# A change to a kernel

A Trainium2 kernel in raw Bass. Each change is traced through the code before it is run; then its result is given, and at the end why.

## The inputs

From the reference program:

~~~python
D_MODEL = 1024
BATCH = 1
SEQ = 512
DEPTH = 1
N_META = 16
HEAD_DIM = 64
SWA_Q_HEADS = D_MODEL // (2 * HEAD_DIM)
SWA_KV_HEADS = max(SWA_Q_HEADS // 4, 1)
SWA_GROUP = SWA_Q_HEADS // SWA_KV_HEADS
FOX_HEADS = D_MODEL // (2 * HEAD_DIM)
SWA_Q_W = SWA_Q_HEADS * HEAD_DIM
SWA_KV_W = SWA_KV_HEADS * HEAD_DIM
FOX_W = FOX_HEADS * HEAD_DIM
D_MIX = SWA_Q_W + FOX_W
OFF_QA = SWA_Q_W
OFF_KA = OFF_QA + SWA_KV_W
OFF_VA = OFF_KA + SWA_KV_W
OFF_QB = OFF_VA + FOX_W
OFF_KB = OFF_QB + FOX_W
OFF_VB = OFF_KB + FOX_W
D_PROJ = OFF_VB + FOX_HEADS
WINDOW = 128
BLOCK = 128
N_BUCKETS = 32
MAX_DISTANCE = 128
D_FF = -(-8 * D_MODEL // (3 * 256)) * 256
EPS = 1e-6
NEG_INF = -1e30
CHUNK = 64
A_HEADS = 8
A_DK = 128
A_DV = 128
A_QK = A_HEADS * A_DK
A_V = A_HEADS * A_DV
CONV_W = 4
CONV_CH = 2 * A_QK + A_V
B_HEADS = 8
B_DK = 128
B_DV = 128
B_K = B_HEADS * B_DK
B_V = B_HEADS * B_DV
IN_SPLITS = (A_QK, A_QK, A_V, A_HEADS, A_HEADS, A_V, B_K, B_V, B_K, B_V, D_MODEL, D_MODEL)
def setup_inputs(seed=0):
    out = dict(first_inputs(seed))
    for name, value in second_inputs(seed + 1).items():
        if name != "x":
            out[name + "_2"] = value
    return out
def setup_inputs(seed=0):
    import zlib
    import numpy as np
    out = dict(_drawn_inputs(seed))
    spreads = {}
    factors = {'sinks': 8.0,
     'norm1_2': 4.811,
     'a_onorm_2': 19.729,
     'b_lower_bound_2': 31.036,
     'b_onorm_2': 64.0,
     'norm2_2': 30.224,
     'final_norm_2': 8.08}
    for name, (base, spread) in spreads.items():
        noise = np.random.default_rng([zlib.crc32(name.encode()), seed]).standard_normal(out[name].shape)
        drawn = base * np.exp(spread * noise) if base else spread * noise
        out[name] = jnp.asarray(drawn.astype(out[name].dtype))
    for name, factor in factors.items():
        out[name] = (out[name] * factor).astype(out[name].dtype)
    return out
~~~

## The kernel

This version passes the check below. Parts that the changes do not touch are left out, as marked.

~~~python
from contextlib import ExitStack
import numpy as np
import concourse.bass as bass
from concourse import mybir
F32 = mybir.dt.float32
F32R = mybir.dt.float32r
I32 = mybir.dt.int32
U32 = mybir.dt.uint32
ALU = mybir.AluOpType
ACT = mybir.ActivationFunctionType
AX = mybir.AxisListType.X
P = 128
D = 1024
DT = D // P
META = 16
SEQ = 512
L = META + SEQ
HL = L // 2
TT = SEQ // P
HD = 64
H = 8
KV = 2
WIN = 128
# ... lines 24 to 37 left out
UV = 8
PARTS = 4
PART = PAIRS // PARTS
NPARTS = TT * PARTS
RING = 4
PAIR = 2
# ... lines 44 to 54 left out
FIRST_OF = {}
# ... lines 56 to 68 left out
TOE = 1024
# ... lines 70 to 78 left out
def build(nc, xT, weights, params, consts, placing, toeplitz, sinks, keys, final_norm, experts, out):
    with ExitStack() as ctx:
        def sb(name, shape, dt=F32):
            return ctx.enter_context(nc.sbuf_tensor(name, shape, dt))
        def sem(name):
            return ctx.enter_context(nc.semaphore(name))
# ... lines 85 to 87 left out
        ps = ctx.enter_context(nc.psum_tensor("ps", [P, 8, 512], F32))
        def second_names(*spans):
            tensors, at = [], 0
            with ExitStack() as given_back:
                for name, first, tiles, width in spans:
                    if first > at:
                        given_back.enter_context(nc.sbuf_tensor("up_to_" + name, [P, first - at], F32R))
                    tensors.append(given_back.enter_context(nc.sbuf_tensor(name, [P, tiles, width], F32R)))
                    at = first + tiles * width
            return tensors
        at_hi = RING * D
        at_n = at_hi + PAIR * D
        at_arena = at_n + DT * L
        ring_r, w_hi, n_hi, *slots_r = second_names(
            ("ring_r", 0, RING * DT, P), ("w_hi", at_hi, PAIR * DT, P), ("n_hi", at_n, DT, L),
# ... lines 103 to 109 stand in the diff
        w_hi_f = sb("w_hi_f", [P, PAIR, DT, P])
        n_all = sb("n_all", [P, DT, L])
        arena = sb("arena", [P, 8 * DT * SEQ])
        con = sb("con", [P, CONST_W])
# ... lines 114 to 116 left out
        small = sb("small", [P, 64])
# ... lines 118 to 123 left out
        ident, ones, causal = const("ident"), const("ones"), const("causal")
        level_mask = const("level").rearrange("p (l i) -> p l i", i=P)
        sel = const("sel").rearrange("p (h i) -> p h i", i=P)
# ... lines 127 to 130 left out
        slot = DT * SEQ
        flat_h = h_all[:, :, :].rearrange("p k t -> p (k t)")
        def region(at, *shape):
            n = int(np.prod(shape))
            v = arena[:, at:at + n] if at < 8 * slot else flat_h[:, at - 8 * slot:at - 8 * slot + n]
            if len(shape) == 2:
                v = v.rearrange("p (a b) -> p a b", b=shape[1])
            if len(shape) == 3:
                v = v.rearrange("p (a b c) -> p a b c", b=shape[1], c=shape[2])
# ... lines 140 to 166 stand in the diff
        assert (DT + 2 * FT) * L <= 8 * slot - DT * L
        def tokens(n):
            return region(B[n], DT, SEQ)
        def parts(n):
            return slots_r[n][:, :, :]
        def blocks(n):
            return region(B[n], TT, H, P)
        rows = region(B[6], SEQ)
# ... lines 175 to 189 left out
        hi_ready = sem("hi_ready")
        w_ready = sem("w_ready")
# ... lines 192 to 195 left out
        evac = sem("evac")
# ... lines 197 to 210 left out
        scores_taken = sem("scores_taken")
        logits_ready = sem("logits_ready")
        exp_done = sem("exp_done")
        probs_ready = sem("probs_ready")
        probsT_ready = sem("probsT_ready")
# ... lines 216 to 221 stand in the diff
        conv_done = sem("conv_done")
        silu_done = sem("silu_done")
        s = {name: sem(name) for name in (
# ... lines 225 to 230 left out
            "dots", "gelu", "diag", "v_used", "y_ready", "y_act", "y_out", "stored")}
        uv_in = [sem(f"uv_in{i}") for i in range(UV)]
        block = ctx.enter_context(nc.Block())
# ... lines 234 to 252 stand in the diff
        qpk = region(at, 2 * PH, SEQ); at += 2 * PH * SEQ
        fin_g = region(at, D); at += D
        diag = region(at, UV, P); at += UV * P
# ... lines 256 to 274 left out
        def _(sp):
# ... lines 276 to 289 left out
            sp.wait_ge(s["stored"], 16 * TT)
        @block.tensor
        def _(pe):
            mm, tr = nc.tensor.matmul, nc.tensor.transpose
# ... lines 294 to 299 left out
            def banks():
                n = count["evac"]
                count["evac"] += 1
                if n >= 3:
                    pe.wait_ge(evac, n - 2)
# ... lines 305 to 309 left out
            def project(tiles, src, width, fresh=False, after=None):
                for n in range(tiles):
# ... lines 312 to 315 left out
                    for half in range(halves):
                        cs = slice(half * hw, half * hw + hw)
                        for k in range(DT):
                            if fresh and n == 0 and half == 0:
                                count["norm"] += 1
                                pe.wait_ge(norm_ready, count["norm"])
                            last = three(ps[:, b + half, 0:hw], [p[:, k, :] for p in w], [x[:, k, cs] for x in src],
                                         k == 0, k == DT - 1)
# ... lines 324 to 330 stand in the diff
                    pe.wait_ge(evac, at if meta or n == 0 else at - 1)
                    b = 0 if meta else 4 * (n % 2)
                    for c in range(PAIR):
                        w = [p.rearrange("p (k a) b -> p k (a b)", a=PAIR) for p in take()]
                        groups = [(ps[:, b + t, 0:256], slice(META * meta + t * P, META * meta + (t + 1) * P)) for t in range(TT)]
                        if meta:
                            groups.append((ps[0:META, 6 + n % 2, 0:256], slice(0, META)))
                        for out_, cs in groups:
                            for k in range(DT // PAIR):
# ... lines 340 to 345 stand in the diff
                pe.wait_ge(sq_ready, count["sq"])
                width = src.shape[-1]
                halves = 2 if width > 512 else 1
                hw = width // halves
                for half in range(halves):
                    last = mm(ps[:, 6 + half, 0:hw], ones, src[:, k, half * hw:half * hw + hw],
# ... lines 352 to 357 left out
            def sums_behind(src):
                def after(n):
                    if n >= 2:
                        sum_tile(src, n - 2)
                    if n == DT - 1:
                        sum_tile(src, n - 1)
                        sum_tile(src, n)
# ... lines 365 to 371 left out
            pe.wait_ge(evac, 1)
            count["evac"] = 1
            def forget_logits(n):
                if n:
                    return
                for half in range(2):
                    for k in range(DT):
                        last = mm(ps[0:H, 6 + half, 0:HL], w_f[:, k, :], full1[:, k, half * HL:half * HL + HL],
                                  start=(k == 0), stop=(k == DT - 1))
# ... lines 381 to 387 stand in the diff
            flat_m = bias_mr.rearrange("p t h m -> p (t h m)")
            for j in range(4):
                mm(ps[:, j, :], flip, flat_w[:, j * 512:j * 512 + 512], start=True, stop=True)
            mm(ps[:, 4, :], flip, flat_m[:, P:5 * P], start=True, stop=True)
            mm(ps[0:META, 5, 0:P], flip[0:META, P - META:P], flat_m[0:META, 0:P], start=True, stop=True
# ... lines 393 to 432 stand in the diff
                    scores(n)
                if 2 <= n < len(ITEMS) + 2:
                    turn(n - 2)
# ... lines 436 to 438 left out
            project(8, (n_hi, mix1_lo), L, True, sums_behind(y1_squares))
# ... lines 440 to 443 left out
            c0 = count["chunk"]
            with pe.Fori(0, FT // 2) as i:
                for j in range(4):
                    w = w_hi[:, (c0 + j) % PAIR], ring_r[:, (c0 + j) % RING]
                    pe.wait_ge(w_ready, i * 4 + (c0 + j + 1))
# ... lines 449 to 501 left out
            for which in range(3):
                src = (rowE, rowG, rows)[which]
                for hd in range(H):
                    if bc >= 4:
                        pe.wait_ge(s["bc_taken"], bc - 3)
                    mm(ps[:, bc % 4, :], sel[0:H, hd, :], src[0:H, :], start=True, stop=True).then_inc(s["bc_ready"], 1)
# ... lines 508 to 718 left out
        def _(act):
            fn = nc.scalar.activation
            count = {"chunk": 0, "sumsq": 0, "link": 0, "full": 0, "h": 0}
            def link(ins):
                count["link"] += 1
                ins.then_inc(act_link, 1)
                act.wait_ge(act_link, count["link"])
            def upper(n):
                act.wait_ge(chunk_in[n % RING], 16 * (n // RING + 1))
                if n >= PAIR:
                    act.wait_ge(chunk_done, n - PAIR + 1)
                fn(w_hi[:, n % PAIR], ring[:, n % RING], ACT.Copy).then_inc(hi_ready, 1)
# ... lines 731 to 735 left out
            def split(full, hi, wait=True):
# ... lines 737 to 739 left out
                fn(hi, full, ACT.Copy).then_inc(xhi_ready, 1)
            def low_parts_back(n):
                act.wait_ge(low_moved, low_parts_moved(n))
                for k in range(DT):
                    fn(parts(n)[:, k, :], tokens(n)[:, k, :], ACT.Copy).then_inc(norm_ready, 1)
            def square(dst, src):
                fn(dst, src, ACT.Square).then_inc(sq_ready, 1)
# ... lines 747 to 751 left out
            def inverse_root(width, rstd=rstd):
# ... lines 753 to 756 left out
                link(fn(rstd[:, 0:width].rearrange("p (a b) -> p a b", b=hw), ps[:, 6:6 + halves, 0:hw], ACT.Ln,
                        scale=1.0 / D, bias=small[:, 0:1]))
                fn(rstd[:, 0:width], rstd[:, 0:width], ACT.Exp, scale=-0.5).then_inc(rstd_ready, 1)
            def bank_of(name, n):
                return 2 * ((TILE[name] + n) % 3)
            def two(name, n):
                b = bank_of(name, n)
                return ps[:, b:b + 2, 0:HL]
            def view2(x):
                return x.rearrange("p (a b) -> p a b", b=HL)
# ... lines 767 to 770 left out
            act.dma_start(toe_c, toeplitz).then_inc(consts_in, 16)
            act.dma_start(h_all[:, :, :], xT.rearrange("(k p) t -> p k t", p=P)).then_inc(consts_in, 16)
            act.dma_start(sink, sinks.partition_broadcast(P)).then_inc(consts_in, 16)
# ... lines 774 to 780 left out
            fn(toe_r[0:H, :].rearrange("p (a b) -> p a b", b=512), ps[0:H, 0:2, :], ACT.Copy).then_inc(evac, 1)
            act.wait_ge(evac, 1)
            act.dma_start(scratch.ap(), toe_r[0:H, :]).then_inc(toe_out, 16)
            act.wait_ge(toe_out, 16)
            act.dma_start(bias_wr, bass.AP(scratch, 0, [[1, P], [TOE, H], [1, 2 * WIN]])).then_inc(bias_in, 16)
            for t in range(TT + 1):
                q0 = 0 if t == 0 else META + P * (t - 1)
                qn = META if t == 0 else P
# ... lines 789 to 791 left out
            for k in range(DT):
                split(full1[:, k, :], n_hi[:, k, :])
            act.wait_ge(f_ready, 1)
            fn(f_row[0:H, :].rearrange("p (a b) -> p a b", b=HL), ps[0:H, 6:8, 0:HL], ACT.Identity,
               bias=param("b_forget")[0:H, :]).then_inc(f_act, 1)
            act.wait_ge(f_dve, 1)
            link(fn(f_abs[0:H, :], f_abs[0:H, :], ACT.Exp, scale=-1.0))
# ... lines 799 to 806 stand in the diff
                tile()
                w = min(256, 640 - n * 256)
                fn(v1[0:META, 0, n * 256:n * 256 + w], ps[0:META, 6 + n % 2, 0:w], ACT.Copy)
                fn(v1[:, 1:5, n * 256:n * 256 + w], ps[:, 0:4, 0:w],
                   ACT.Copy).then_inc(evac, 1)
            act.wait_ge(toe_ready, 2)
            fn(bias_w.rearrange("p (a c) k -> p a (c k)", c=2), ps[:, 0:4, :], ACT.Copy)
            fn(bias_m[:, 1:5].rearrange("p t h m -> p (t h m)"), ps[:, 4, :], ACT.Copy)
# ... lines 815 to 841 stand in the diff
                if 2 <= n < len(ITEMS) + 2:
                    take_turned(n - 2)
                if n >= 3:
                    take_mixed(n - 3)
            meet(act, 3)
            for k in range(DT):
                split(mix1[:, k, :], n_hi[:, k, :], False)
            for n in range(8):
                tile()
                square(view2(y1_squares[:, n, :]), two("out1", n))
                fn(view2(y1[:, n, :]), two("out1", n), ACT.Copy).then_inc(evac, 1)
# ... lines 853 to 858 left out
            c0 = count["chunk"]
            def upper_ahead(i, j):
                act.wait_ge(chunk_in[(c0 + j + 2) % RING], (i + ((c0 + j + 2) // RING + 1)) * 16)
                act.wait_ge(chunk_done, i * 4 + (c0 + j + 1))
                fn(w_hi[:, (c0 + j) % PAIR], ring[:, (c0 + j + 2) % RING], ACT.Copy).then_inc(hi_ready, 1)
            with act.Fori(0, FT // 2) as i:
                for j in range(2):
                    upper_ahead(i, 2 * j)
                    act.wait_ge(ff_done, i * 2 + (j + 1))
                    fn(view2(gtmp[:, j, :]), ps[:, 4 * j:4 * j + 2, 0:HL], ACT.Silu).then_inc(gated, 1)
# ... lines 869 to 871 left out
            for n in range(DT):
# ... lines 873 to 875 left out
                fn(view2(y1[:, n, :]), two("down", n), ACT.Copy).then_inc(evac, 1)
# ... lines 877 to 879 left out
            act.dma_start(h_rest.ap(), h_all[:, :, META:L]).then_inc(h_moved, 16)
# ... lines 881 to 888 left out
            fn(rowX[0:H, :], ps[0:H, 7, :], ACT.Identity, bias=param("dt_bias")[0:H, :]).then_inc(s["row_act"], 1)
# ... lines 890 to 892 left out
            for n in range(25):
                if n < 24:
# ... lines 895 to 897 left out
                    fn(cx[:, n % 2, 3:3 + SEQ], ps[:, bank_of("a_q", n), :], ACT.Copy).then_inc(evac, 1)
# ... lines 899 to 903 left out
            def head_norms(quads, source, scale):
                nonlocal norm_quads
                base = norm_quads
                def sq(q):
                    if q >= 2:
                        act.wait_ge(s["l2_done"], base + q - 1)
# ... lines 910 to 912 left out
                for q in range(quads):
                    act.wait_ge(s["l2_sum"], base + q + 1)
                    r = normr[:, 4 * (q % 2):4 * (q % 2) + 4, :]
                    link(fn(r, ps[:, 4 * (q % 2):4 * (q % 2) + 4, :], ACT.Ln, scale=scale, bias=small[:, 0:1]))
                    fn(r, r, ACT.Exp, scale=-0.5).then_inc(s["l2_rstd"], 1)
# ... lines 918 to 926 left out
            fn(small[0:H, 4:5], param("a_log")[0:H, :], ACT.Exp).then_inc(s["row_act"], 1)
            act.wait_ge(s["row_dve"], 3)
            fn(rowE[0:H, :], rowG[0:H, :], ACT.Exp)
            fn(rows[64:64 + H, :], rowX[0:H, :], ACT.Exp).then_inc(s["row_act"], 1)
            act.wait_ge(s["rowT_ready"], 1)
            fn(rowT[:, :, :], ps[:, 0, :].rearrange("p (t r) -> p t r", r=P), ACT.Copy).then_inc(s["rowT_taken"], 1)
# ... lines 933 to 937 left out
            for t in range(TT):
                fn(DEC[:, t], DEC[:, t], ACT.Exp).then_inc(s["dec_exp"], 1)
# ... lines 940 to 942 left out
            for g in range(8):
                act.wait_ge(s["tr_ready"], g + 1)
                for j in range(4):
                    hd = 4 * (g % 2) + j
                    last = fn(VB[:, g // 2, hd, :], ps[:, g % 2, j * P:(j + 1) * P], ACT.Copy,
                              scale=rowT[:, g // 2, hd:hd + 1])
                last.then_inc(s["tr_taken"], 1)
            for g in range(8):
                act.wait_ge(s["tr_ready"], 8 + g + 1)
                for j in range(4):
                    hd = 4 * (g % 2) + j
                    fn(KG[:, g // 2, hd, :], ps[:, g % 2, j * P:(j + 1) * P], ACT.Copy,
                       scale=rowT[:, g // 2, 32 + hd:33 + hd])
                    last = fn(KD[:, g // 2, hd, :], ps[:, g % 2, j * P:(j + 1) * P], ACT.Copy,
                              scale=rowT[:, g // 2, 64 + hd:65 + hd])
# ... lines 958 to 1040 left out
            for g in range(8):
                act.wait_ge(s["tr_ready"], 24 + g + 1)
                fn(quad(KD2, g), bank(4 + g % 2), ACT.Copy).then_inc(s["tr_taken"], 1)
            act.wait_ge(s["hb_dve"], 2)
            fn(glast[:, :, :], BC[:, :, C - 1:SEQ:C], ACT.Exp)
            fn(E, BC, ACT.Exp).then_inc(s["lev_exp"], 1)
            meet(act, 18)
            act.dma_start(h_all[:, :, META:L], h_rest.ap()).then_inc(h_moved, 16)
# ... lines 1049 to 1061 left out
            for n in range(8):
                tile()
                act.wait_ge(evac, TILE["out2"] + n + 1)
                square(n_all[:, n, META:L], h_all[:, n, META:L])
            act.dma_start(sk, keys.rearrange("p (n k) -> p n k", k=NKEYS)).then_inc(keys_in, 16)
            meet(act, 23)
            inverse_root(SEQ, rstd2)
            def gate_exp(n):
                act.wait_ge(s["gate_in"], n + 1)
                gt = gates[:, n // PARTS, (n % PARTS) * PART:(n % PARTS + 1) * PART]
                fn(gt, gt, ACT.Exp).then_inc(s["gate_exp"], 1)
            for k in range(DT):
                split(tokens(2)[:, k, :], hi2[:, k, :])
            for n in range(16):
                tile()
                fn(qpk[:, n, :], ps[:, bank_of("pq", n), :], ACT.Copy).then_inc(evac, 1)
# ... lines 1078 to 1084 left out
            def tok_copy(t):
                act.wait_ge(s["tok_mm"], t + 1)
                for half in range(2):
                    fn(h2tok[t][:, half * 512:half * 512 + 512], ps[:, 4 + half, :], ACT.Copy).then_inc(s["tok_out"], 1)
            for t in range(TT):
                tok_copy(t)
            for n in range(NPARTS):
# ... lines 1092 to 1098 left out
                if n % PARTS == PARTS - 1:
# ... lines 1100 to 1102 left out
                    link(fn(squares, ps[:, 2 * (t % 2):2 * (t % 2) + 2, :].rearrange("p a b -> p (a b)"), ACT.Square,
                            accum_out=small[:, 40:41]))
                    link(fn(small[:, 41:42], small[:, 40:41], ACT.Ln, scale=1.0 / D, bias=small[:, 0:1]))
                    fn(small[:, 42:43], small[:, 41:42], ACT.Exp, scale=-0.5).then_inc(s["y_act"], 1)
        @block.vector
        def _(dve):
            v = nc.vector
            count = {"link": 0, "rstd": 0, "gated": 0, "xhi": 0}
            def link(ins):
                count["link"] += 1
                ins.then_inc(dve_link, 1)
                dve.wait_ge(dve_link, count["link"])
# ... lines 1115 to 1143 left out
            normalise(full1, h_all, param("ln_pre_mix"), L, n_hi, low1)
            dve.wait_ge(f_act, 1)
            v.scalar_tensor_tensor(f_abs[0:H, :], f_row[0:H, :], -1.0, f_row[0:H, :], ALU.mult, ALU.max
                                   ).then_inc(f_dve, 1)
            dve.wait_ge(f_act, 2)
            link(v.scalar_tensor_tensor(f_row[0:H, :], f_row[0:H, :], 0.0, f_abs[0:H, :], ALU.min, ALU.subtract))
# ... lines 1150 to 1199 stand in the diff
            add_normed(y1, param("ln_post_mix"), L)
            meet(dve, 4)
            normalise(y1, h_all, param("ln_pre_ffn"), L, n_hi, low1)
            v.memset(small[:, 6:7], 0.0).then_inc(ff_done, 2)
            c0 = FIRST_OF["gate_up"]
            with dve.Fori(0, FT // 2) as i:
                for j in range(2):
                    dve.wait_ge(gated, i * 2 + (j + 1))
                    dve.wait_ge(chunk_done, i * 4 + (c0 + 2 * j + 2))
# ... lines 1209 to 1225 left out
            for n in range(24):
                dve.wait_ge(evac, TILE["a_q"] + n + 1)
# ... lines 1228 to 1259 left out
            v.tensor_scalar(rows[96:96 + H, :], rowG[0:H, :], -1.0, None, ALU.mult).then_inc(s["row_dve"], 1)
            dve.wait_ge(s["row_act"], 3)
            v.tensor_tensor(rows[32:32 + H, :], rows[0:H, :], rowE[0:H, :], ALU.mult).then_inc(s["row_dve"], 1)
# ... lines 1263 to 1277 left out
            v.memset(small[0:H, 5:6], 0.0).then_inc(s["dec_ready"], 1)
# ... lines 1279 to 1301 left out
            X, XT = blocks(1), blocks(2)
# ... lines 1303 to 1385 left out
            def join(u):
                lv, half = u // 2, u % 2
# ... lines 1388 to 1441 left out
            for n in range(8):
                v.tensor_tensor(OBt[:, n, :], OBt[:, n, :], gate("b_gate", n), ALU.mult).then_inc(evac, 1)
# ... lines 1444 to 1447 left out
            for n in range(8):
                g_ = gate("g_b", n)
                link(v.tensor_tensor(g_, YA[:, n, :], g_, ALU.mult))
                v.tensor_tensor(MX[:, n, :], MX[:, n, :], g_, ALU.add).then_inc(evac, 1)
# ... lines 1452 to 1456 left out
            for n in range(8):
                dve.wait_ge(chunk_done, FIRST_OF["out2"] + n + 1)
                v.tensor_tensor(hx[:, n, :], hx[:, n, :], ps[:, 2 * ((TILE["out2"] + n) % 3), :], ALU.add).then_inc(evac, 1)
# ... lines 1460 to 1482 left out
            def best_pairs(n):
                t, part = n // PARTS, n % PARTS
                cols = slice(part * PART, (part + 1) * PART)
# ... lines 1486 to 1517 left out
                v.tensor_copy(idxu[:, t, cols], e_hl[:, 0, :]).then_inc(s["idx_ready"], 1)
                link(v.tensor_tensor(gt, gt, gsum[:, :].unsqueeze(2).to_broadcast([P, 2, TOPK]), ALU.mult))
            def scale_out(t):
# ... lines 1521 to 1523 left out
                v.scalar_tensor_tensor(outb, ps[:, 2 * (t % 2):2 * (t % 2) + 2, :].rearrange("p a b -> p (a b)"),
                                       small[:, 42:43], fin_g, ALU.mult, ALU.mult).then_inc(s["y_out"], 1)
# ... lines 1526 to 1529 left out
            for n in range(NPARTS):
# ... lines 1531 to 1533 left out
                for loop in range(2):
                    first = (n * PART + loop * PART // 2) // UV
                    with dve.Fori(0, PART // UV // 2) as i:
                        for g in range(UV // 2):
                            for sl in (2 * g, 2 * g + 1):
                                dve.wait_ge(uv_in[sl], (i + (first + 1)) * 16)
                                last = v.scalar_tensor_tensor(uv[:, sl, 0:D], uv[:, sl, 0:D], 1.0, h2tok[t], ALU.mult, ALU.mult,
                                                              accum_out=hdot[:, sl:sl + 1])
                            last.then_inc(s["dots"], 1)
                            dve.wait_ge(s["gelu"], i * (UV // 2) + (UV // 2 * first + g + 1))
# ... lines 1544 to 1548 left out
                        (best_keys, best_pairs)[loop](n + 2)
                if part == 0 and t >= 1:
                    scale_out(t - 1)
            scale_out(TT - 1)
# ... lines 1553 to 1558 stand in the diff
                                 ).then_inc(w_ready, 1)
            levels_at = FIRST_OF["b_gate"]
            with pool.Fori(0, levels_at // RING) as i:
                for j in range(RING):
# ... lines 1563 to 1566 left out
            for u in range(2 * len(LEVELS)):
                hs = slice(4 * (u % 2), 4 * (u % 2) + 4)
                pool.wait_ge(s["lev_exp"], u + 1)
                if u >= 2:
                    pool.wait_ge(s["lev_mm"], TT * (u + 1))
                g_.tensor_tensor(QL[:, hs, :], QB[:, hs, :], E[:, hs, :], ALU.mult).then_inc(s["lev_q"], 1)
# ... lines 1573 to 1580 left out
            for n in range(TT * PAIRS):
                if n % PART == 0:
                    pool.wait_ge(s["idx_ready"], n // PART + 1)
                if n == UV // 2:
                    pool.wait_ge(s["tok_mm"], TT)
# ... lines 1586 to 1593 left out
    def put(name, value, rows=P):
# ... lines 1595 to 1601 left out
    same = j // C == i // C
# ... lines 1603 to 1623 left out
def weight_stream(w_in, w_out, w_gate_up, w_down, w_in2, branch_a, branch_b, w_out2, w_pq):
    def chunks(w, cols=None):
# ... lines 1626 to 1628 left out
    heads = [4 * half + m for m in range(4) for half in range(2)]
# ... lines 1630 to 1636 left out
    rows = np.concatenate([head_cols, np.arange(q, 2 * q)])
# ... lines 1638 to 1654 left out
def small_parameters(w):
# ... lines 1656 to 1660 left out
    cols = lambda x: x.reshape(-1, P).T
    for name, src in (("ln_pre_mix", "ln_pre_mix"), ("ln_post_mix", "ln_post_mix"), ("ln_pre_ffn", "ln_pre_ffn"),
                      ("ln_post_ffn", "ln_post_ffn"), ("norm1", "norm1_2"), ("norm2", "norm2_2"),
                      ("a_onorm", "a_onorm_2"), ("b_onorm", "b_onorm_2")):
# ... lines 1665 to 1701 left out
~~~

## The check

Each version is built for the chip and then run in the instruction-level simulator with its race detector on. The run must end, and the outputs must be finite and agree with the reference within bounds. A version can fail by a data race, a semaphore race, a deadlock, NaN or inf, wrong values, a read of memory that it has not written, or a refusal by the build. The simulator fills memory that was never written with NaN and refuses most reads of bytes that still belong to an earlier tile.

## Change 1, to the kernel above

~~~diff
--- before.py
+++ after.py
@@ -103,7 +103,7 @@
             *[(f"slot{n}_r", at_arena + n * DT * SEQ, DT, SEQ) for n in range(8)])
         ring_r = ring_r[:, :, :].rearrange("p (c k) m -> p c k m", k=DT)
         w_hi = w_hi[:, :, :].rearrange("p (c k) m -> p c k m", k=DT)
-        mix1_lo, low1 = second_names(("mix1_lo", at_arena + 13 * L + 5 * 640, DT, L),
+        mix1_lo, low1 = second_names(("mix1_lo", at_arena + 18 * L + 5 * 640, DT, L),
                                      ("low1", at_arena + 8 * DT * SEQ - DT * L, DT, L))
         ff_lo, ff_hi = second_names(("ff_lo", at_arena + DT * L, FT, L), ("ff_hi", at_arena + (DT + FT) * L, FT, L))
         ring = sb("ring", [P, RING, DT, P])
@@ -140,27 +140,27 @@
             return v
         B = [at * slot for at in range(9)]
         at = 0
-        qk1 = region(at, 13, L); at += 13 * L
+        q1 = region(at, 8, L); at += 8 * L
+        k1 = region(at, 5, 2 * L).rearrange("p t (s c) -> p t s c", s=2); at += 10 * L
         v1 = region(at, 5, 640); at += 5 * 640
+        at_mix = at
         mix1 = region(at, DT, L); at += DT * L
         bias_wr = region(at - DT * L, H, 2 * WIN)
         bias_mr = region(at - DT * L + H * 2 * WIN, 5, H, META)
         bias_w = region(at, H, 2 * WIN); at += H * 2 * WIN
         bias_m = region(at, 5, H, META); at += 5 * H * META
-        logit = region(at, 2, L + 2); at += 2 * (L + 2)
-        prob = region(at, 4, L + 2); at += 4 * (L + 2)
-        probT = region(at, 2, 5 * P); at += 2 * 5 * P
-        toe_c = region(at, TOE); at += TOE
-        toe_r = region(at, TOE); at += TOE
-        f_row = region(at, L); at += L
-        f_abs = region(at, L); at += L
-        negcum = region(at, L); at += L
-        ones_row = region(at, L); at += L
+        f_row, f_abs, negcum, ones_row = (region(at + i * L, L) for i in range(4))
+        toe_c, toe_r = region(at, TOE), region(at + 4 * L, TOE)
+        prob = region(at, 3, 2 * (L + 2)).rearrange("p n (s c) -> p n s c", s=2); at += 6 * (L + 2)
         sink = region(at, H); at += H
         rstd = region(at, L); at += L
+        full1 = region(at, DT, L)
+        neg = region(at, H, L); at += H * L
+        assert at <= 8 * slot - DT * L
+        logit = region(at, 2, 2 * (L + 2)).rearrange("p n (s c) -> p n s c", s=2); at += 4 * (L + 2)
+        probT = region(at, 2, 5, 2 * P).rearrange("p n t (s q) -> p n t s q", s=2); at += 4 * 5 * P
+        assert at <= 8 * slot
         rstd2 = region(B[4] + slot // 2, SEQ)
-        assert at <= 8 * slot - DT * L
-        full1 = region(13 * L + 5 * 640 + DT * L + 512, DT, L)
         y1_squares = region(8 * slot - DT * L, DT, L)
         y1 = region(0, DT, L)
         ff = region(DT * L, FT, L)
@@ -216,6 +216,9 @@
         probsT_taken = sem("probsT_taken")
         mixed = sem("mixed")
         mixed_taken = sem("mixed_taken")
+        keys_zeroed = sem("keys_zeroed")
+        neg_ready = sem("neg_ready")
+        neg_taken = sem("neg_taken")
         gated = sem("gated")
         ff_done = sem("ff_done")
         conv_in = sem("conv_in")
@@ -234,19 +237,19 @@
         def meet(eng, n):
             eng.drain().then_inc(phase, 1)
             eng.wait_ge(phase, 3 * n)
-        ITEMS = [(tt, kind, hd) for tt in range(TT + 1) for kind in range(2) for hd in range(H)]
+        ITEMS = [(tt, kind, pair) for tt in range(TT + 1) for pair in range(4) for kind in range(2)]
         def item(n):
-            tt, kind, hd = ITEMS[n]
+            tt, kind, pair = ITEMS[n]
             q0, qn = (0, META) if tt == 0 else (META + P * (tt - 1), P)
-            tiles = [0] if tt == 0 else [0] + ([tt - 1] if kind == 0 and tt > 1 else
-                                               list(range(1, tt)) if kind == 1 else []) + [tt]
-            segs, col = [], 0
-            for t in tiles:
-                k0, kn = (0, META) if t == 0 else (META + P * (t - 1), P)
-                segs.append((t, k0, kn, col))
-                col += kn
-            half, tile = (hd // 4, hd % 4) if kind == 0 else (hd % 2, hd // 2)
-            return tt, kind, hd, q0, qn, segs, col, slice(HD * half, HD * half + HD), tile
+            first = max(1, tt - 1) if kind == 0 else 1
+            tiles = [(t, META + P * (t - 1)) for t in range(first, tt + 1)]
+            keys = k1[:, 0] if kind == 0 else k1[:, 1 + pair]
+            heads = slice(pair, pair + 5, 4) if kind == 0 else slice(2 * pair, 2 * pair + 2)
+            return tt, kind, pair, q0, qn, tiles, P * len(tiles), q1[:, pair + 4 * kind, q0:q0 + qn], keys, heads
+        FIRST = META + 3 * P
+        def stat(base, n, rows, head=None):
+            at = base + 2 * (n % 4)
+            return small[0:rows, at:at + 2] if head is None else small[0:rows, at + head:at + head + 1]
         uv = region(0, UV, 2 * D)
         at = UV * 2 * D
         sk = region(at, 2 * PH, NKEYS); at += 2 * PH * NKEYS
@@ -324,7 +327,7 @@
                     last.then_inc(chunk_done, 1)
                     if after:
                         after(n)
-            def token_major(tiles, src, meta):
+            def token_major(tiles, src, meta, after=None):
                 for n in range(tiles):
                     at = count["evac"]
                     count["evac"] += 1
@@ -340,6 +343,8 @@
                                 last = three(out_, [x[:, c * DT // PAIR + k, cs] for x in src], [p[:, k, :] for p in w],
                                              c == 0 and k == 0, c == PAIR - 1 and k == DT // PAIR - 1)
                         last.then_inc(chunk_done, 1)
+                        if after:
+                            after(PAIR * n + c)
                 pe.wait_ge(evac, count["evac"])
             def sum_tile(src, k):
                 count["sq"] += 1
@@ -381,7 +386,19 @@
                 last.then_inc(f_ready, 1)
             project(13, (n_hi, low1), L, True, forget_logits)
             meet(pe, 1)
-            token_major(3, (n_hi, low1), True)
+            def spread_negcum(n):
+                for u in ((0, 1), (2, 3), (4,), (5,), (6,), (7, 8))[n]:
+                    if u >= 2:
+                        pe.wait_ge(neg_taken, u - 1)
+                    if u < H:
+                        last = mm(ps[:, 4 + u % 2, :], sel[0:H, u, :], negcum[0:H, META:L], start=True, stop=True)
+                    else:
+                        for hd in range(H):
+                            last = mm(ps[:, 4, hd * META:(hd + 1) * META], sel[0:H, hd, :], negcum[0:H, 0:META],
+                                      start=True, stop=True)
+                    last.then_inc(neg_ready, 1)
+            token_major(3, (n_hi, low1), True, spread_negcum)
+            pe.wait_ge(neg_taken, H + 1)
             pe.wait_ge(bias_in, 16 * (TT + 2))
             flip = const("flip")
             flat_w = bias_wr.rearrange("p h k -> p (h k)")
@@ -393,40 +410,46 @@
                ).then_inc(toe_ready, 1)
             meet(pe, 2)
             def scores(n):
-                tt, kind, hd, q0, qn, segs, cols, rws, tile = item(n)
+                tt, kind, pair, q0, qn, tiles, real, q, keys, heads = item(n)
+                p = n % 2
                 if n >= 2:
                     pe.wait_ge(scores_taken, n - 1)
-                q = qk1[rws, tile + (0 if kind == 0 else 5), q0:q0 + qn]
-                b = 2 * (n % 2)
-                if kind == 0:
-                    runs = [(0, META, 0)] + ([(segs[1][1], cols - META, META)] if tt else [])
-                    for k0, kn, c0 in runs:
-                        last = mm(ps[0:qn, b, c0:c0 + kn], q, qk1[rws, 4, k0:k0 + kn], start=True, stop=True)
+                cols = META + real
+                if kind == 0 and tt > 2:
+                    spans = [(2 * p, 0, 0, META), (2 * p, META, tiles[0][1], real)]
                 else:
-                    for k0 in range(0, cols, 512):
-                        kn = min(512, cols - k0)
-                        mm(ps[0:qn, b + k0 // 512, 0:kn], q, qk1[rws, 9 + tile, k0:k0 + kn], start=True, stop=False)
-                        last = mm(ps[0:qn, b + k0 // 512, 0:kn], sel[0:H, hd, 0:qn], negcum[0:H, k0:k0 + kn],
-                                  start=False, stop=True)
+                    spans = [(2 * p, 0, 0, min(cols, FIRST))] + ([(6, 0, FIRST, P)] if cols > FIRST else [])
+                for h in range(2):
+                    for b, c0, k0, kn in spans:
+                        out_ = ps[0:qn, b + h, c0:c0 + kn] if b < 6 else ps[0:qn, 6, P * h:P * h + P]
+                        diagonal = kind == 1 and k0 + kn == cols
+                        last = mm(out_, q, keys[:, h, k0:k0 + kn], start=True, stop=not diagonal)
+                        if diagonal:
+                            last = mm(out_[:, kn - qn:kn], ident[0:qn, 0:qn], causal[0:qn, 0:qn], start=False, stop=True)
                 last.then_inc(scores_ready, 1)
             def turn(n):
-                tt, kind, hd, q0, qn, segs, cols, rws, tile = item(n)
+                tt, kind, pair, q0, qn, tiles, real, q, keys, heads = item(n)
                 pe.wait_ge(probs_ready, n + 1)
                 if n >= 1:
                     pe.wait_ge(probsT_taken, n)
-                for j, (t, k0, kn, c0) in enumerate(segs):
-                    last = tr(ps[0:kn, 4 + j // 4, (j % 4) * P:(j % 4) * P + qn], prob[0:qn, n % 4, c0:c0 + kn],
-                              ident[0:qn, 0:qn])
+                if len(tiles) == 4:
+                    pe.wait_ge(mixed_taken, 2 * (n - 1))
+                for h in range(2):
+                    last = tr(ps[0:META, 4 + h, 3 * P:3 * P + qn], prob[0:qn, n % 3, h, 0:META], ident[0:qn, 0:qn])
+                    for j in range(len(tiles)):
+                        out_ = ps[:, 4 + h, j * P:(j + 1) * P] if j < 3 else ps[:, 7, (2 + h) * P:(3 + h) * P]
+                        last = tr(out_, prob[:, n % 3, h, META + j * P:META + (j + 1) * P], ident)
                 last.then_inc(probsT_ready, 1)
             def weigh(n):
-                tt, kind, hd, q0, qn, segs, cols, rws, tile = item(n)
-                pe.wait_ge(probsT_taken, n + 1)
-                if n >= 2:
-                    pe.wait_ge(mixed_taken, n - 1)
-                v0 = HD * (hd // 4) if kind == 0 else P + HD * hd
-                for j, (t, k0, kn, c0) in enumerate(segs):
-                    last = mm(ps[rws, 6 + n % 2, 0:qn], v1[0:kn, t, v0:v0 + HD], probT[0:kn, n % 2, j * P:j * P + qn],
-                              start=(j == 0), stop=(j == len(segs) - 1))
+                tt, kind, pair, q0, qn, tiles, real, q, keys, heads = item(n)
+                pe.wait_ge(probsT_taken, min(n + 2, len(ITEMS)))
+                if n >= 1:
+                    pe.wait_ge(mixed_taken, 2 * n)
+                v0 = 0 if kind == 0 else P + P * pair
+                out_ = ps[:, 7, 0:2 * P].rearrange("p (s q) -> p s q", s=2)[:, :, 0:qn]
+                last = mm(out_, v1[0:META, 0, v0:v0 + P], probT[0:META, n % 2, 0, :, 0:qn], start=True, stop=not tiles)
+                for j, (t, k0) in enumerate(tiles):
+                    last = mm(out_, v1[:, t, v0:v0 + P], probT[:, n % 2, 1 + j, :, :], start=False, stop=j == len(tiles) - 1)
                 last.then_inc(mixed, 1)
             for n in range(len(ITEMS) + 3):
                 if n < len(ITEMS):
@@ -799,8 +822,15 @@
             fn(f_abs[0:H, :], f_abs[0:H, :], ACT.Ln, bias=small[0:H, 1:2]).then_inc(f_act, 1)
             for n in range(13):
                 tile()
-                fn(view2(qk1[:, n, :]), two("in1", n), ACT.Copy,
-                   scale=HD ** -0.5 if n < 4 or 5 <= n < 9 else 1.0).then_inc(evac, 1)
+                if n < 4 or 5 <= n < 9:
+                    fn(view2(q1[:, n if n < 4 else n - 1, :]), two("in1", n), ACT.Copy, scale=HD ** -0.5).then_inc(evac, 1)
+                else:
+                    if n == 4:
+                        act.wait_ge(keys_zeroed, 1)
+                    for h in range(2):
+                        r = slice(HD * h, HD * h + HD)
+                        last = fn(view2(k1[r, max(0, n - 8), h, :]), two("in1", n)[r], ACT.Copy)
+                    last.then_inc(evac, 1)
             meet(act, 1)
             for n in range(3):
                 tile()
@@ -815,27 +845,33 @@
             fn(bias_m[0:META, 0].rearrange("p h m -> p (h m)"), ps[0:META, 5, 0:P], ACT.Copy)
             meet(act, 2)
             def exps(n):
-                tt, kind, hd, q0, qn, segs, cols, rws, tl = item(n)
+                tt, kind, pair, q0, qn, tiles, real, q, keys, heads = item(n)
                 act.wait_ge(logits_ready, n + 1)
-                if n >= 4:
-                    act.wait_ge(probsT_ready, n - 3)
-                w = cols + (1 if kind == 0 else 0)
-                fn(prob[0:qn, n % 4, 0:w], logit[0:qn, n % 2, 0:w], ACT.Exp, bias=small[0:qn, 32 + n % 4:33 + n % 4],
-                   accum_out=small[0:qn, 36 + n % 4:37 + n % 4]).then_inc(exp_done, 1)
+                if n >= 3:
+                    act.wait_ge(probsT_ready, n - 2)
+                w = META + real + (1 if kind == 0 else 0)
+                for h in range(2):
+                    last = fn(prob[0:qn, n % 3, h, 0:w], logit[0:qn, n % 2, h, 0:w], ACT.Exp, bias=stat(16, n, qn, h),
+                              accum_out=stat(24, n, qn, h))
+                last.then_inc(exp_done, 1)
             def take_turned(n):
-                tt, kind, hd, q0, qn, segs, cols, rws, tl = item(n)
+                tt, kind, pair, q0, qn, tiles, real, q, keys, heads = item(n)
                 act.wait_ge(probsT_ready, n + 1)
                 if n >= 2:
                     act.wait_ge(mixed, n - 1)
-                flat = ps[:, 4:6, :].rearrange("p a b -> p (a b)")
-                last = fn(probT[0:META, n % 2, 0:qn], flat[0:META, 0:qn], ACT.Copy)
-                if len(segs) > 1:
-                    last = fn(probT[:, n % 2, P:len(segs) * P], flat[:, P:len(segs) * P], ACT.Copy)
+                last = fn(probT[0:META, n % 2, 0, :, 0:qn], ps[0:META, 4:6, 3 * P:3 * P + qn], ACT.Copy)
+                near = min(len(tiles), 3)
+                if near:
+                    last = fn(probT[:, n % 2, 1:1 + near].rearrange("p t s q -> p s t q"),
+                              ps[:, 4:6, 0:near * P].rearrange("p s (t q) -> p s t q", q=P), ACT.Copy)
+                if len(tiles) > 3:
+                    last = fn(probT[:, n % 2, 4].rearrange("p s q -> p (s q)"), ps[:, 7, 2 * P:4 * P], ACT.Copy)
                 last.then_inc(probsT_taken, 1)
             def take_mixed(n):
-                tt, kind, hd, q0, qn, segs, cols, rws, tl = item(n)
+                tt, kind, pair, q0, qn, tiles, real, q, keys, heads = item(n)
                 act.wait_ge(mixed, n + 1)
-                fn(mix1[rws, tl + 4 * kind, q0:q0 + qn], ps[rws, 6 + n % 2, 0:qn], ACT.Copy).then_inc(mixed_taken, 1)
+                fn(mix1[0:HD, pair + 4 * kind, q0:q0 + qn], ps[0:HD, 7, 0:qn], ACT.Copy
+                   ).then_inc(mixed_taken, 1)
             for n in range(len(ITEMS) + 3):
                 if n < len(ITEMS):
                     exps(n)
@@ -1150,50 +1186,59 @@
             link(v.tensor_tensor_scan(f_abs[0:H, :], ones_row[0:H, :], f_row[0:H, :], 0.0, ALU.mult, ALU.add))
             v.tensor_scalar(negcum[0:H, :], f_abs[0:H, :], -1.0, None, ALU.mult)
             meet(dve, 1)
+            for u in range(H + 1):
+                dve.wait_ge(neg_ready, u + 1)
+                if u < H:
+                    v.tensor_copy(neg[:, u, META:L], ps[:, 4 + u % 2, :]).then_inc(neg_taken, 1)
+                else:
+                    v.tensor_copy(neg[:, :, 0:META], ps[:, 4, 0:H * META].rearrange("p (h m) -> p h m", m=META)
+                                  ).then_inc(neg_taken, 1)
             meet(dve, 2)
             def logits(n):
-                tt, kind, hd, q0, qn, segs, cols, rws, tl = item(n)
+                tt, kind, pair, q0, qn, tiles, real, q, keys, heads = item(n)
+                p = n % 2
                 dve.wait_ge(scores_ready, n + 1)
                 if n >= 2:
                     dve.wait_ge(exp_done, n - 1)
-                b = 2 * (n % 2)
-                lg = logit[0:qn, n % 2, :]
+                lg = logit[0:qn, p]
+                w = META + real
                 if kind == 0:
-                    last = v.tensor_tensor(lg[:, 0:META], ps[0:qn, b, 0:META], bias_m[0:qn, tt, hd, :], ALU.add)
+                    last = v.tensor_tensor(lg[:, :, 0:META], ps[0:qn, 2 * p:2 * p + 2, 0:META], bias_m[0:qn, tt, heads, :], ALU.add)
                     if tt:
-                        wn = cols - META
-                        last = v.tensor_tensor(lg[:, META:cols], ps[0:qn, b, META:cols],
-                                               bias_w[:, hd, 2 * WIN - wn:2 * WIN], ALU.add)
-                    last.then_inc(scores_taken, 1)
-                    link(v.tensor_copy(lg[:, cols:cols + 1], sink[0:qn, hd:hd + 1]))
-                    w = cols + 1
+                        last = v.tensor_tensor(lg[:, :, META:w], ps[:, 2 * p:2 * p + 2, META:w],
+                                               bias_w[:, heads, 2 * WIN - real:2 * WIN], ALU.add)
                 else:
-                    d0 = cols - qn
-                    for a, e in ((0, min(d0, 512)),):
-                        if e > a:
-                            v.tensor_copy(lg[:, a:e], ps[0:qn, b, a:e])
-                    for a, e in ((d0, min(cols, 512)), (max(512, d0), cols)):
-                        if e > a:
-                            last = v.tensor_tensor(lg[:, a:e], ps[0:qn, b + a // 512, a % 512:a % 512 + e - a],
-                                                   causal[0:qn, a - d0:e - d0], ALU.add)
-                    last.then_inc(scores_taken, 1)
-                    w = cols
+                    near = min(w, FIRST)
+                    last = v.tensor_tensor(lg[:, :, 0:near], ps[0:qn, 2 * p:2 * p + 2, 0:near], neg[0:qn, heads, 0:near], ALU.add)
+                    if w > near:
+                        last = v.tensor_tensor(lg[:, :, near:w], ps[:, 6, 0:2 * P].rearrange("p (s k) -> p s k", s=2),
+                                               neg[:, heads, near:w], ALU.add)
+                last.then_inc(scores_taken, 1)
+                if kind == 0:
+                    link(v.tensor_copy(lg[:, :, w:w + 1], sink[0:qn, heads].unsqueeze(2)))
+                    w += 1
                 dve.wait_ge(scores_taken, n + 1)
-                mx = small[0:qn, 44 + n % 4:45 + n % 4]
-                link(v.tensor_reduce(mx, lg[:, 0:w], AX, ALU.max))
-                v.tensor_scalar(small[0:qn, 32 + n % 4:33 + n % 4], mx, -1.0, None, ALU.mult).then_inc(logits_ready, 1)
+                link(v.tensor_reduce(stat(8, n, qn), lg[:, :, 0:w], AX, ALU.max))
+                v.tensor_scalar(stat(16, n, qn), stat(8, n, qn), -1.0, None, ALU.mult).then_inc(logits_ready, 1)
             def probs(n):
-                tt, kind, hd, q0, qn, segs, cols, rws, tl = item(n)
+                tt, kind, pair, q0, qn, tiles, real, q, keys, heads = item(n)
                 dve.wait_ge(exp_done, n + 1)
-                inv = small[0:qn, 48 + n % 4:49 + n % 4]
-                link(v.reciprocal(inv, small[0:qn, 36 + n % 4:37 + n % 4]))
-                v.tensor_scalar(prob[0:qn, n % 4, 0:cols], prob[0:qn, n % 4, 0:cols], inv, None, ALU.mult
-                                ).then_inc(probs_ready, 1)
-            for n in range(len(ITEMS) + 1):
+                link(v.reciprocal(stat(32, n, qn), stat(24, n, qn)))
+                for h in range(2):
+                    pr = prob[0:qn, n % 3, h, 0:META + real]
+                    last = v.tensor_scalar(pr, pr, stat(32, n, qn, h), None, ALU.mult)
+                last.then_inc(probs_ready, 1)
+            def take_mixed(n):
+                tt, kind, pair, q0, qn, tiles, real, q, keys, heads = item(n)
+                dve.wait_ge(mixed, n + 1)
+                v.tensor_copy(mix1[HD:P, pair + 4 * kind, q0:q0 + qn], ps[HD:P, 7, P:P + qn]).then_inc(mixed_taken, 1)
+            for n in range(len(ITEMS) + 3):
                 if n < len(ITEMS):
                     logits(n)
-                if n >= 1:
+                if 1 <= n < len(ITEMS) + 1:
                     probs(n - 1)
+                if n >= 3:
+                    take_mixed(n - 3)
             meet(dve, 3)
             for k in range(DT):
                 lower(mix1[:, k, :], n_hi[:, k, :], mix1_lo[:, k, :]).then_inc(norm_ready, 1)
@@ -1553,6 +1598,7 @@
         @block.gpsimd
         def _(pool):
             g_ = nc.gpsimd
+            g_.memset(k1, 0.0).then_inc(keys_zeroed, 1)
             def lower(n, wait):
                 pool.wait_ge(hi_ready, wait)
                 g_.tensor_tensor(ring_r[:, n % RING], ring[:, n % RING], w_hi[:, n % PAIR].bitcast(F32), ALU.subtract
~~~

### Trace

1. The diff in order.
 - `mix1_lo` moves to `at_arena + 18 * L + 5 * 640`.
 - The arena map: `qk1` becomes `q1` (8 tiles) and `k1` (5 tiles of two L-wide halves). `prob` gets 3 slots, `logit` and `probT` hold two heads, the `f_row` group overlays `prob`, and `neg` overlays `full1`.
 - Three semaphores: `keys_zeroed`, `neg_ready`, `neg_taken`.
 - `ITEMS` becomes 5 × 4 × 2 = 40 head pairs; `item` is rewritten and `stat` is added.
 - PE: `token_major` takes a callback; `spread_negcum` uses banks 4 and 5; `scores` uses 0–3 and 6, `turn` 4, 5 and 7, `weigh` 7.
 - ACT: key evacuation in halves, `exps`, `take_turned`, and `take_mixed` on rows 0–63.
 - DVE: the `neg` copies, `logits`, `probs`, and `take_mixed` on rows 64–127.
 - Pool: a memset of `k1`.

2. Arena offsets in elements, with L = 528.
 - `q1` 0–4224, `k1` –9504, `v1` –12704, `mix1` –16928, `bias_w` –18976, `bias_m` –19616.
 - `f_row` 19616, `f_abs` 20144, `negcum` 20672, `ones_row` 21200–21728; `toe_c` 19616–20640, `toe_r` 21728–22752.
 - `prob` 19616–22796, `sink` –22804, `rstd` –23332, `full1` and `neg` –27556, under the assert's 28544.
 - `logit` –29676, `probT` –32236, under 32768.
 
 18·528 + 3200 = 12704, so `mix1_lo` sits exactly on `mix1`, as before. Both asserts hold, and the allocated arena does not grow.

3. Do the overlays clash in time?
 - `toe_c` shares bytes with `f_row` and `f_abs`. The ACT copy that takes the Toeplitz product out of PSUM precedes ACT's write of `f_row`, and `toe_c` ends below `negcum` and `ones_row`.
 - `toe_r` leaves by DMA and ACT waits `toe_out`.
 - `prob` covers `negcum`, whose last reader is `spread_negcum`, before `meet(pe, 2)`; `exps` follows `meet(act, 2)`.
 - `neg` covers `full1`, read by `split`, the forget matmuls and DVE's `lower`, all before meet 1; DVE writes `neg` after it.
 - `logit` and `probT` cover `low1` (28544 up), last read by `token_major` before meet 2.
 
 Each pair is separated by a meet, a waited transfer or a semaphore wait.

4. Keys. `n == 4` goes to `k1` tile 0, and 9..12 go to tiles 1..4; queries 5..8 go to `q1` 4..7. ACT writes partitions 0–63 of half 0 and 64–127 of half 1; the rest must be zero. Pool's `g_.memset(k1, 0.0).then_inc(keys_zeroed, 1)` runs first, and ACT's `act.wait_ge(keys_zeroed, 1)` precedes its first key write. PE reads after `meet(pe, 1)`. Zeros and keys are both ordered. Whether an unprinted early line uses 4224–9504 cannot be checked.

5. `spread_negcum`. The callback gets 0..5, so u runs 0..8. u=2 waits `neg_taken` 1, freeing bank 4; u=7 waits 6 (u=5 out of bank 5); u=8 waits 7 (u=6 out of bank 4). DVE waits u+1 and increments per copy. `token_major` uses banks 0–3, 6 and 7, so its open accumulations are untouched. The Toeplitz matmuls into 4 and 5 follow `pe.wait_ge(neg_taken, H + 1)`. The eight 16-column writes start separate groups; the Trainium skill's PSUM page says a start clears bits, not data, and none accumulates afterwards. All of `neg`, metadata columns included, is written.

6. Item indices. Kind 0 with pair 3 gives heads 3 and 7, on rows 0–63 and 64–127 of query tile 3, with key tile 0; kind 1 gives heads 6 and 7 and key tile 4. Both match the old mapping. Zeros in the opposite half of `keys[:, h]` cancel the other head in the K=128 product. At tt=0 there are no tiles and 16 columns. At tt=3, kind 0 has tiles 2 and 3 with real = 256, and `spans` takes metadata and window apart.

7. `scores` at tt=4, kind 1: 528 columns become 400 in bank 2p+h and 128 in bank 6 at P·h. Only the bank 6 span is diagonal, so `causal` lands on its 128 columns. At tt=3, `out_[:, 272:400]` is the diagonal; at tt=0 the 16 × 16 corner. The accumulate falls on columns just set by the same head's start, before the next head starts. An infinite mask would make 0·inf. The `causal` construction is left out; the reference's `NEG_INF` is finite, so no failure is shown.

8. Can bank 6 be overwritten early? Its users are n and n+2, as kinds alternate. `pe.wait_ge(scores_taken, n - 1)` requires item n−2 taken, and that increment is on the last DVE read, which is the bank 6 read when present. Closed.

9. Bank 7 is shared by `weigh` (columns 0–255) and the fourth tile of `turn` (256–511). In PE iteration m+2, `turn(m)` comes after `weigh(m-2)`; its wait `2 * (n - 1)` needs both engines finished with item m−2. `weigh(m-1)` then waits `probsT_taken` m+1, so ACT has finished reading the transposes. Metadata transposes sit at columns 384 up of banks 4 and 5, clear of three 128-column tiles. ACT and DVE may read bank 7 together, but on partitions 0–63 and 64–127; the Trainium skill states that different quadrants of one bank do not collide.

10. Can `mixed_taken` be satisfied by one engine twice? `weigh(n)` waits 2n while `mixed` is at most n, so each reader has at most n increments; 2n means n from each. In `turn(n)` each has at most n−1, so 2(n−1) likewise. The count is unambiguous.

11. Deadlock, middle trip 10: PE `scores(10)` needs DVE item 8; DVE `logits(10)` needs exps through 8; ACT `exps(10)` needs `probsT_ready` 8, from `turn(7)` in trip 9. `turn(8)` needs `probs(8)` from DVE trip 9. ACT `take_turned(8)` needs `mixed` 7, from `weigh(6)` in trip 9. Taking the unprinted call as `weigh(n - 3)`, which the old schedule and `take_mixed(n - 3)` imply, `weigh(7)` waits `probsT_taken` 9, which `take_turned(8)` supplies without needing `weigh(7)`. Both `take_mixed(7)` come last. Trip 42 has `weigh(39)` waiting min(41, 40) = 40. No cycle.

12. Slots. `prob[n % 3]`: `exps(n)` waits `probsT_ready` n−2, so item n−3 is transposed. `probT[n % 2]`: `mixed` n−1 means item n−2 used. `logit`: `exp_done` n−1 likewise. `stat` uses columns 8–39, four pairs each; `exps(n)` writes sums after `logits(n)`, which DVE issues after `probs(n-2)` with its linked reciprocal. The constants in columns 0 and 1 are clear; unprinted users of 8–31 cannot be checked.

13. Shapes and values. `take_turned` copies [128, 2, near, 128] to a permuted view of the same shape, three free dims. `weigh` multiplies 128 value columns by 256 probability columns; the wanted blocks are rows 0–63 of s=0 and 64–127 of s=1, exactly those copied. The sink column follows w and enters the maximum and the sum only. `tensor_reduce` over [qn, 2, w] gives two maxima. Every `tensor_tensor` has a single PSUM input. `rstd` at 22804 still falls inside `ff_hi`, as its old place did.

14. No fault follows from the printed lines. The riskiest access is the fourth transposed tile in bank 7, closed by `pe.wait_ge(mixed_taken, 2 * (n - 1))` and `pe.wait_ge(probsT_taken, min(n + 2, len(ITEMS)))`. What remains open is unseen early arena or `small` users. The forecast is a pass.

Verdict before the run: it passes the check (chance of passing: 82 in 100).

### Result

The version passed the check.

## Why change 1 passed

A near version failed with a data race:

~~~text
RaceCondition: Serialization hazard (Pool instruction with Q7 core 0 writing SBUF partitions 64-79 then Pool instruction with Q7 core 4 writing SBUF partitions 64-79): the earlier instruction is Pool instruction #5 and engine Pool is only synchronized with Pool instructions through #4 when the current instruction issues; two Q7 cores both reading, or both writing, the same 16 SBUF partitions at the same time can corrupt data and hang the Pool engine (seen on trn2 hardware). Make the Pool engine wait for the earlier instruction's completion before it issues the current one.
Earlier instruction:
[cut]
~~~

From that version to this one (the hunks that bear on the fault; 8 others are left out):

~~~diff
--- before.py
+++ after.py
@@ -824,5 +827,5 @@
                 else:
                     if n == 4:
-                        act.wait_ge(keys_zeroed, 2)
+                        act.wait_ge(keys_zeroed, 1)
                     for h in range(2):
                         r = slice(HD * h, HD * h + HD)
@@ -1589,6 +1599,5 @@
         def _(pool):
             g_ = nc.gpsimd
-            for h in range(2):
-                g_.memset(k1[HD * (1 - h):HD * (2 - h), :, h, :], 0.0).then_inc(keys_zeroed, 1)
+            g_.memset(k1, 0.0).then_inc(keys_zeroed, 1)
             def lower(n, wait):
                 pool.wait_ge(hi_ready, wait)
~~~

The easiest place to break was the added Pool instruction. `g_.memset(k1, 0.0)` starts at partition 0 and spans 128 partitions, so core 4 serves partitions 64-79. The first `lower`, `g_.tensor_tensor(ring_r[:, n % RING], ...)`, is also a full-width operation from partition 0, so the same core serves them again and no second core touches them.

The near version split the clear: `g_.memset(k1[HD * (1 - h):HD * (2 - h), :, h, :], 0.0)`. Its h=0 trip starts at partition 64, where cores are counted from that start, so core 0 writes 64-79. This fits the message's earlier instruction #5. The h=1 trip covers only partitions 0-63, cores 0-3, so the later "core 4 writing SBUF partitions 64-79" is likely the first `lower`, which nothing printed makes wait for the memset. `keys_zeroed` is waited on by ACT, not by Pool.

The rule is the message's: two Q7 cores writing the same 16 partitions need Pool to wait for the earlier instruction's completion. The GPSIMD page agrees that consecutive Pool instructions are no barrier between cores. The `keys_zeroed` wait falls from 2 to 1 with the single memset.

On a chip. No chip run of this version is shown, and a pass in the simulator leaves that open.

The trace in hindsight. The forecast was right. Step 4 closed ACT's and PE's use of `k1`, but no step compared the memset's core map with the next Pool instruction, the risk the near run exposes. Step 14 ranked bank 7 as riskiest; its count, `2 * (n - 1)` releases before a four-tile `turn(n)`, recounts correctly in step 9.

Step 11 rested on the unprinted call `weigh(n - 3)`, and steps 4, 7 and 12 left unseen arena users, the `causal` values and `small` users open. The pass means none of these produced a failure in the simulator.

To carry over. When a change adds a Pool instruction, compare its start partition with those of other Pool instructions that no wait or explicit drain on Pool separates from it: different starts can put different Q7 cores on the same 16 partitions, and where both read or both write them, Pool needs a completion wait or an explicit drain even when the tensors differ.
